# A change to a kernel

A Trainium2 kernel in raw Bass. Each change is traced through the code before it is run; then its result is given, and at the end why.

## The inputs

From the reference program:

~~~python
D_MODEL = 1024
BATCH = 1
SEQ = 256
DEPTH = 2
N_A = DEPTH // 2
N_B = DEPTH - N_A
D_FF = 2816
LRU_WIDTH = D_MODEL
LRU_BLOCKS = 4
LRU_BW = LRU_WIDTH // LRU_BLOCKS
CONV_W = 4
LRU_C = 8.0
N_HEADS = 16
HEAD_DIM = 64
D_ATTN = N_HEADS * HEAD_DIM
Q_BLOCK = 128
EPS = 1e-6
GRID_W = 64
CTX_LEN = 256
FOUR_GROUPS = 4
FOUR_GC = D_MODEL // 8
FOUR_WIDTH = FOUR_GROUPS * FOUR_GC
NA_HEADS = 8
NA_HEAD_DIM = D_MODEL // 16
NA_WIDTH = NA_HEADS * NA_HEAD_DIM
NA_WIN_ROWS = 8
NA_WIN_COLS = 16
POOL_SIZES = (2, 4, 8, 16)
POOL_GC = D_MODEL // len(POOL_SIZES)
MLP_HIDDEN = 4 * D_MODEL
N_MOD = 6
RMS_EPS = 1e-6
N_EVEN = (DEPTH + 1) // 2
N_ODD = DEPTH // 2
_drawn_inputs = setup_inputs
def setup_inputs(seed=0):
    out = dict(first_inputs(seed))
    for name, value in second_inputs(seed + 1).items():
        if name != "x":
            out[name + "_2"] = value
    return out
def setup_inputs(seed=0):
    import zlib
    import numpy as np
    out = dict(_drawn_inputs(seed))
    spreads = {}
    factors = {'ffn1_norm': 8.0,
     'mix_norm': 4.568,
     'a_b_r': 8.0,
     'a_b_i': 8.0,
     'kv_norm': 5.112,
     'k_norm': 8.0,
     'q_norm': 8.0,
     'ffn2_norm': 8.0,
     'norm1_g_2': 7.466,
     'norm2_g_2': 14.7,
     'q_norm_g_2': 24.853,
     'k_norm_g_2': 8.0,
     'rpb_2': 64.0,
     'pool_scale_2': 28.168}
    for name, (base, spread) in spreads.items():
        noise = np.random.default_rng([zlib.crc32(name.encode()), seed]).standard_normal(out[name].shape)
        drawn = base * np.exp(spread * noise) if base else spread * noise
        out[name] = __import__('jax').numpy.asarray(drawn.astype(out[name].dtype))
    for name, factor in factors.items():
        out[name] = (out[name] * factor).astype(out[name].dtype)
    return out
~~~

## The kernel

This version passes the check below. Parts that the changes do not touch are left out, as marked.

~~~python
from contextlib import ExitStack
import numpy as np
from concourse import bass, mybir
F32 = mybir.dt.float32
F32R = mybir.dt.float32r
ALU = mybir.AluOpType
ACT = mybir.ActivationFunctionType
AX_X = mybir.AxisListType.X
P = 128
D = 1024
T = 256
NC = D // P
# ... lines 13 to 17 left out
HD = 64
# ... lines 19 to 21 left out
UNIT = 1024
RING = 8
AHEAD = 6
LAG = 2
GROUPS = [(0, 0), (0, 1), (0, 4), (0, 5), (0, 2), (0, 3), (0, 6), (0, 7), (0, 8), (0, 9), (0, 10), (0, 11)]
# ... lines 27 to 29 left out
CTX_GROUPS = [[0, 1], [4, 5]]
# ... lines 31 to 54 left out
assert UNITS % RING == 0
# ... lines 56 to 73 left out
SPLIT = []
for _c in range(UNITS):
    SPLIT.append((SPLIT[-1] if SPLIT else 0) + (_c not in MOD_UNIT))
# ... lines 77 to 115 left out
class Signals:
    def __init__(self, sem):
# ... lines 118 to 126 left out
        self.hi_ready = sem("hi_ready")
        self.lo_ready = sem("lo_ready")
        self.unit_used = sem("unit_used")
# ... lines 130 to 250 left out
def build(nc, stream, x_in, ctx_in, small, consts, late, poolmat, tab, out):
    with ExitStack() as es:
        def sb(name, cols, dt=F32):
            return es.enter_context(nc.sbuf_tensor(name, [P, cols], dt))
        raw = sb("raw", RING * UNIT)
        w_hi = sb("w_hi", RING * UNIT, F32R)
        w_lo = sb("w_lo", RING * UNIT, F32R)
# ... lines 258 to 273 left out
        u_both, u_hi = u_all[:, :, 0:2 * T], u_all[:, :, T:3 * T]
# ... lines 275 to 310 left out
        def u_lo(k, t0=0, t1=None):
            t1 = t0 + T if t1 is None else t1
            at = 0 if t0 < T else 2 * T
            return u_all[:, k, at + t0:at + t1]
        def half(b):
            return slice(b * 512, (b + 1) * 512)
        def bank2(b):
            return psum[:, b, :].rearrange("p (k t) -> p k t", k=2)
# ... lines 319 to 322 left out
        S = Signals(sem)
        raw_landed = [sem(f"raw_landed{n}") for n in range(RING // 2)]
# ... lines 325 to 327 left out
        def _(sp):
            sp.dma_start(prm[:, :], small).then_inc(S.params_in, 16)
            def load(pair, src, i=0):
                slot = pair % (RING // 2)
                sp.dma_start(raw[:, 2 * slot * UNIT:2 * (slot + 1) * UNIT], src).then_inc(raw_landed[slot], 16)
            for pair in range(RING // 2):
# ... lines 334 to 339 left out
            with sp.Fori(1, UNITS // RING) as i:
                for slot in range(RING // 2):
                    sp.wait_ge(S.lo_ready, RING * i + 2 * slot + 2 - RING)
                    load(slot, stream[i * (RING // 2) + slot])
            sp.wait_ge(S.out_done, 4 * 16)
        @block.gpsimd
        def _(pool):
# ... lines 347 to 364 left out
            def sum_groups(name):
                for g in HOME[name]:
                    l, at = GROUPS[g][0], 4 * GROUPS[g][1]
                    pool.wait_ge(S.lo_ready, last_unit(g) + 1)
                    group_sum(mod_acc[MOD_ACC[g]], S.mod_summed, g + 1, mod[:, l, at:at + 4, 0], S.mod_in, g + 1)
                    for f in range(2):
                        if g == CTX_GROUPS[f][-1]:
                            for n in range(2):
                                at = 4 * GROUPS[CTX_GROUPS[f][n]][1]
                                group_sum(ctx_acc[n], S.ctx_summed, 2 * f + n + 1, mod[:, 0, at:at + 4, 1], S.ctx_mod_in, 2 * f + n + 1)
            pool.wait_ge(S.hi_ready, 4)
# ... lines 376 to 398 left out
        def _(act):
            sc = nc.scalar
            nxt = [0]
            def split_hi(c):
                if c in MOD_UNIT:
                    return
                slot = c % RING
                act.wait_ge(raw_landed[slot // 2], 16 * (c // RING + 1))
                before = [n for n in range(c - RING, -1, -RING) if n not in MOD_UNIT]
                if before:
                    act.wait_ge(S.unit_used, SPLIT[before[0]] + 1)
                u = slice(slot * UNIT, (slot + 1) * UNIT)
                sc.activation(w_hi[:, u], raw[:, u], ACT.Copy).then_inc(S.hi_ready, 1)
# ... lines 412 to 432 left out
            def gain_operand(gain, name, norm=True, early=0, t0=0):
                for b in range(4):
                    x_updated(name, b)
                    for k in (2 * b, 2 * b + 1):
                        sc.activation(u_hi[:, k, t0:t0 + T], x[:, k, :], ACT.Identity, scale=col(gain, k))\
# ... lines 438 to 449 left out
            def normed_operand(n, shift):
                for k in range(NC):
                    act.wait_ge(S.full_ready, NC * n + k + 1)
                    sc.activation(u_hi[:, k, 0:T], ck(buf[3])[:, k, :], ACT.Identity, bias=shift(k))\
                      .then_inc(S.operand_hi, 1)
            def swiglu(name):
# ... lines 456 to 465 left out
                for j in range(FFS - 2):
                    hidden(j, unit_at(name, "down", j) if j >= 2 else 0)
                    pump_to(c0 + RING + j if j < 2 else unit_at(name, "down", j))
# ... lines 469 to 474 left out
            def context_hi(k):
                act.wait_ge(S.ctx_full, k + 1)
                sc.activation(u_hi[:, k, T:2 * T], ck(buf[3])[:, k, :], ACT.Identity, bias=part(0, 0, k, 1))\
                  .then_inc(S.ctx_hi, 1)
            def shift_operand(l):
                sc.activation(u_hi[:, :, T:TS], part(l, 3).unsqueeze(2).broadcast_to([P, NC, 2]), ACT.Copy)\
                  .then_inc(S.shift_hi, 1)
            def mlp_hi(name, gain, b):
                x_updated(name, b)
                for k in (2 * b, 2 * b + 1):
                    sc.activation(u_hi[:, k, 0:T], x[:, k, :], ACT.Identity, scale=ty(gain, k)).then_inc(S.operand_hi, 1)
# ... lines 486 to 488 left out
            def sqrelu(name):
# ... lines 490 to 492 left out
                def pumped(j):
                    return min(unit_at(name, "up", j + 1) + 1 + RING + int(name == "mlp0" and j < MLS - 3), last - 1 - 2 * (j == MLS - 2)) if j + 1 < MLS else last - 1
# ... lines 495 to 507 left out
                for j in range(MLS):
                    hidden(j)
                    if j == 0:
                        pump_to(c0 + RING)
                    elif j == 1:
                        pump_to(c0 + 5 + RING)
                    else:
                        pump_to(pumped(j))
                    if name == "mlp0" and j == 4:
                        sc.activation(u_hi[:, :, TS:TS + 2], part(1, 0).unsqueeze(2).broadcast_to([P, NC, 2]), ACT.Copy)\
                          .then_inc(S.pool_shift_hi, 1)
            def first_hi(b):
                x_updated("start", b)
                for k in (2 * b, 2 * b + 1):
                    sc.activation(u_hi[:, k, 0:T], x[:, k, :], ACT.Identity, scale=col("ffn1_0", k))\
# ... lines 523 to 550 left out
            def xc_hi(b):
                act.wait_ge(S.conv_tap, 2 * (CONV - 1) * (b + 1))
                sc.activation(u_hi[:, 2 * b:2 * b + 2, T:2 * T], xc[:, 2 * b:2 * b + 2, :], ACT.Copy)\
                  .then_inc(S.xc_hi, 1)
            def r_gate(n):
# ... lines 556 to 558 left out
                for k in (2 * n, 2 * n + 1):
                    sc.activation(r[:, k, :], bank2(n)[:, k % 2, :], ACT.Tanh, bias=ty("brh", k), scale=0.5).then_inc(S.r_read, 1)
            def i_gate(n):
                act.wait_ge(S.i_ready, n + 1)
                for k in (2 * n, 2 * n + 1):
                    sc.activation(ig[:, k, :], bank2(n)[:, k % 2, :], ACT.Tanh, bias=ty("bih", k), scale=0.5).then_inc(S.i_read, 1)
# ... lines 565 to 580 left out
            def y_hi(b):
                act.wait_ge(S.lru_y, b + 1)
                sc.activation(u_hi[:, 2 * b:2 * b + 2, 0:T], ck(buf[1])[:, 2 * b:2 * b + 2, :], ACT.Copy)\
# ... lines 584 to 694 left out
            def attended_hi(g):
                act.wait_ge(S.o_ready, g + 1)
                sc.activation(u_hi[:, g, 0:T], psum[:, 5, T:2 * T], ACT.Copy).then_inc(S.operand_hi, 1)
# ... lines 698 to 746 left out
            def four_hi(g):
                act.wait_ge(S.dft3, g + 1)
                sc.activation(u_hi[:, g, 0:T], psum[:, 7, 0:T], ACT.Copy).then_inc(S.operand_hi, 1)
# ... lines 750 to 785 left out
            def na_hi(m):
                act.wait_ge(S.na_o, m + 1)
                sc.activation(u_hi[:, 4 + m, 0:T], bank2(7)[:, m % 2, :], ACT.Copy).then_inc(S.operand_hi, 1)
# ... lines 789 to 838 left out
        def _(dve):
# ... lines 840 to 846 left out
            def split_lo(c):
# ... lines 848 to 850 left out
                dve.wait_ge(S.hi_ready, SPLIT[c])
                u = slice((c % RING) * UNIT, (c % RING + 1) * UNIT)
                ve.tensor_tensor(w_lo[:, u], raw[:, u], w_hi[:, u].bitcast(F32), ALU.subtract).then_inc(S.lo_ready, 1)
# ... lines 854 to 862 left out
            def modulate(c, g, q):
                dve.wait_ge(raw_landed[(c % RING) // 2], 16 * (c // RING + 1))
# ... lines 865 to 874 left out
                w = [raw[:, (c % RING) * UNIT + kk * 512:(c % RING) * UNIT + (kk + 1) * 512] for kk in range(2)]
# ... lines 876 to 913 left out
            def update_x(name, coef=None, banks=range(4)):
                for b in banks:
# ... lines 916 to 919 left out
                    else:
                        for k in (2 * b, 2 * b + 1):
                            ins = ve.scalar_tensor_tensor(x[:, k, :], bank2(b)[:, k % 2, :], coef(k), x[:, k, :],
# ... lines 923 to 984 left out
            def swiglu(name):
                c0, h0 = AT[name], STEPS[name]
                def hidden(j, between=0):
                    dve.wait_ge(S.up_ready, h0 + j + 1)
                    b, both = UP_BANK[j], t2.rearrange("p (k t) -> p k t", k=2)
                    if j < PLAIN:
                        ve.tensor_tensor(both, bank2(b), over2(rstd[:, :]), ALU.mult).then_inc(S.up_scaled, 1)
# ... lines 992 to 1004 left out
                for j in range(FFS - 2):
                    hidden(j, unit_at(name, "down", j) - 1 if j >= 3 else 0)
                    pump_to(c0 + RING + j if j < 2 else unit_at(name, "down", j) - 1)
# ... lines 1008 to 1022 left out
            def add_bias(l, at, end, c=0):
                link(ve.tensor_tensor(mod[:, l, at:end, c], mod[:, l, at:end, c],
                                      prm[:, COL["bmod"] + 48 * l + at:COL["bmod"] + 48 * l + end], ALU.add))
# ... lines 1026 to 1029 left out
            def sqrelu(name):
# ... lines 1031 to 1033 left out
                def pumped(j):
                    return min(unit_at(name, "up", j + 1) + 1 + RING, last - 1 - 2 * (j == MLS - 2)) if j + 1 < MLS else last - 1
                def scaled(j, dst, shift, bank):
                    dve.wait_ge(S.up_ready, h0 + j + 1)
                    ve.tensor_copy(ty(shift, n=2).unsqueeze(2), psum[:, bank:bank + 2, T:T + 1])
                    ve.tensor_tensor(dst.rearrange("p (k t) -> p k t", k=2), psum[:, bank:bank + 2, 0:T],
# ... lines 1040 to 1057 left out
                for j in range(MLS):
                    hidden(j)
                    if j == 0:
                        scaled(2, third, "s_third", 2)
                        pump_to(c0 + RING)
                    elif j == 1:
                        pump_to(c0 + 5 + RING)
# ... lines 1065 to 1094 left out
            for b in range(4):
                acc_ready("rec", b)
                ve.tensor_tensor(pad[:, 2 * b:2 * b + 2, CONV - 1:], bank2(b), over2(rstd[:, :]), ALU.mult)\
                  .then_inc(S.acc_read, 1)
            xc = ck(buf[0])
            def xc_lo(b):
                dve.wait_ge(S.xc_hi, b + 1)
                ve.tensor_tensor(u_lo(slice(2 * b, 2 * b + 2), T), xc[:, 2 * b:2 * b + 2, :],
# ... lines 1103 to 1127 left out
            def read_gate(b):
                acc_ready("gate", b)
                ve.tensor_tensor(ck(buf[1])[:, 2 * b:2 * b + 2, :], bank2(4 + b), over2(rstd[:, :]), ALU.mult)\
# ... lines 1131 to 1142 left out
            def y_lo(b):
                dve.wait_ge(S.operand_hi, NC * OPS["y"] + 2 * b + 2)
                ve.tensor_tensor(u_lo(slice(2 * b, 2 * b + 2)), ck(buf[1])[:, 2 * b:2 * b + 2, :],
# ... lines 1146 to 1274 left out
            def weight_argument(g):
                dve.wait_ge(S.cum_ready, g + 1)
                z = by_head(z_slots[g % 4])
                ve.tensor_tensor(z[:, :, 0:T], z[:, :, 0:T], bank2(4), ALU.subtract)
                ve.tensor_tensor(z[:, :, T:STICK], z[:, :, T:STICK], bank2(5)[:, 0, :].rearrange("p (h c) -> p h c", h=2),
# ... lines 1280 to 1382 left out
            def na_scores(i):
# ... lines 1384 to 1389 left out
                at = (h % 4) * 6 * HD + (2 - 2 * qt) * HD
                t = tabs[h // 4][:, at:at + T]
                bias = bass.AP(t.tensor, t.offset, [t.ap[0], [TABW - at, 2], [1, T]])
                ve.tensor_tensor_reduce(na_slots[i % 4].rearrange("p (k t) -> p k t", k=2), bank2(4 + hh), bias,
# ... lines 1394 to 1400 left out
            def na_lo(m):
                dve.wait_ge(S.operand_hi, NC * OPS["mixed"] + 4 + m + 1)
                ve.tensor_tensor(u_lo(4 + m), bank2(7)[:, m % 2, :], u_hif[:, 4 + m, 0:T],
# ... lines 1404 to 1461 left out
            def scale_z(g):
                dve.wait_ge(S.shift_copied, g // 2 + 1)
                for qt in range(2):
                    ins = ve.scalar_tensor_tensor(ck(buf[3])[:, 2 * g + qt, :], bank2(4 + g)[:, qt, :], tok_scale[:, qt:qt + 1],
# ... lines 1466 to 1492 left out
        def _(pe):
            te = nc.tensor
            def unit_ready(c, i=0):
                pe.wait_ge(S.lo_ready, RING * i + c + 1)
            def operand(name, k):
                pe.wait_ge(S.operand_ready, NC * OPS[name] + k + 1)
            def read(name, b):
                pe.wait_ge(S.acc_read, 4 * RD[name] + b + 1)
            def norm_sum(name):
                n = NRM[name]
                if name in PE_SUMS:
                    for k in range(NC):
                        pe.wait_ge(S.sq_ready, 4 * n + k // 2 + 1)
                        ins = te.matmul(psum[:, NORM_BANK.get(name, 7), 0:T], ones, buf[4][:, k * T:(k + 1) * T], start=k == 0,
                                        stop=k == NC - 1)
                    ins.then_inc(S.ms_psum, 1)
                    return
                if name in POOL_SUMS:
                    pe.wait_ge(S.ctx_ssq, 1)
                else:
                    pe.wait_ge(S.ssq_ready, DVE_SUMS[name] + 1)
                if n == 0:
                    pe.wait_ge(S.consts_in, 16)
                if name == "ctx":
                    pe.wait_ge(S.k_out, 4)
                te.matmul(psum[:, NORM_BANK.get(name, 7), 0:T], ones, buf[4][:, 0:T], start=True, stop=True)\
                  .then_inc(S.ms_psum, 1)
            def product(dst, c, at, hi, lo, first, last, begins=None):
                w = slice((c % RING) * UNIT + at, (c % RING) * UNIT + at + P)
                ins = te.matmul(dst, w_hi[:, w], hi, start=first, stop=False, skip_group_check=True)
                done = int(begun[0] != c) if begins is None else begins
                if done:
                    ins.then_inc(S.unit_used, done)
                    begun[0] = c
                te.matmul(dst, w_hi[:, w], lo, start=False, stop=False, skip_group_check=True)
                return te.matmul(dst, w_lo[:, w], hi, start=False, stop=last, skip_group_check=True)
            begun = [-1]
            def all_k(c, i, dst, w=T):
                unit_ready(c, i)
                for k in range(NC):
                    ins = product(dst, c, k * P, u_hi[:, k, 0:w], u_lo(k) if w == T else m_lo[:, k, 0:w], k == 0, k == NC - 1)
                return ins
            def by_chunk(c, op, dsts, done, w=T, shared=True, between=None):
                unit_ready(c + len(dsts) - 1)
                for k in range(NC):
                    operand(op, k)
                    for s in range(len(dsts)):
                        ins = product(dsts[s], c + s, k * P, u_hi[:, k, 0:w], u_lo(k) if w == T else m_lo[:, k, 0:w],
                                      k == 0 and (s % 2 == 0 or not shared), k == NC - 1,
                                      begins=int(k == (NC - 1 if s else 2 if between else 0)))
                        if k == NC - 1 and s % 2:
                            ins.then_inc(done, 1)
                    if between and k == 1:
                        between()
                begun[0] = c + len(dsts) - 1
            def one_k(c, i, hi, lo, b0, first, last, free=None):
                unit_ready(c, i)
                for n in range(NC):
                    if free and n % 2 == 0:
                        free(n // 2)
                    ins = product(bank2(b0 + n // 2)[:, n % 2, :], c, n * P, hi, lo, first and n % 2 == 0, last)
                    if last and n % 2:
                        ins.then_inc(S.acc_ready, 1)
                return ins
            def project(name, op, b0, free=None, hooks={}, first=0, end=NC, unit0=None):
                for k in range(first, end):
                    operand(op, k)
                    one_k((AT[name] if unit0 is None else unit0) + k - first, 0, u_hi[:, k, 0:T], u_lo(k), b0, k == 0, k == NC - 1,
                          free if k == 0 else None)
                    if k in hooks:
                        hooks[k]()
            def diagonal_block(c, n, b0, t0, done, begins=None):
                if n % 2 == 0:
                    unit_ready(c)
                for kk in range(2):
                    for mo in range(2):
                        k = 2 * n + kk
                        ins = product(bank2(b0 + n)[:, mo, :], c, ((n % 2) * 4 + kk * 2 + mo) * P,
                                      u_hi[:, k, t0:t0 + T], u_lo(k, t0), kk == 0 and mo == 0, kk == 1,
                                      begins=None if begins is None else begins * (kk == 0 and mo == 0))
                ins.then_inc(done, 1)
            def up(c, i, j, bank, h0):
                if not isinstance(j, int) or j > 2:
                    pe.wait_ge(S.up_scaled, h0 + j - 1)
# ... lines 1577 to 1590 stand in the diff
                    pe.wait_ge(S.up_added, a0 + j - PLAIN - 1)
                else:
                    pe.wait_ge(S.up_scaled, h0 + j - 1)
                wide_k(c, i, bank)
                wide_k(c + 1, i, bank + 1).then_inc(S.up_ready, 1)
            def swiglu(name, norm, free=lambda: None):
                c0, h0, a0 = AT[name], STEPS[name], FFN_AT[name] * (FFS - PLAIN)
                def down(j, slot, c, i=0, first=False, last=False):
                    pe.wait_ge(S.hid_ready, h0 + j + 1)
                    one_k(c, i, ff_hi[:, slot, :], ff_lo[:, slot, :], 0, first, last)
                first = [bank2(UP_BANK[j])[:, n, :] for j in range(2) for n in range(2)]
                if name == "ffn0":
                    by_chunk(c0, name, first[:1], S.up_ready)
                    all_k(c0 + 1, 0, first[1]).then_inc(S.up_ready, 1)
                    up(c0 + 2, 0, 1, UP_BANK[1], h0)
                else:
                    by_chunk(c0, name, first, S.up_ready)
                norm_sum(norm)
                free()
                up(unit_at(name, "up", 2), 0, 2, UP_BANK[2], h0)
                up(unit_at(name, "up", 3), 0, 2, UP_BANK[3], h0)
                pe.wait_ge(S.ms_ready, NRM[norm] + 1)
                down(0, 0, unit_at(name, "down", 0), first=True)
                down(1, 1, unit_at(name, "down", 1))
                for j in range(PLAIN, 10):
                    wide_up(unit_at(name, "up", j), 0, j, UP_BANK[j], h0, a0)
                    down(j - 2, (j - 2) % 4, unit_at(name, "down", j - 2))
                with pe.Fori(0, (FFS - 10) // 4) as i:
                    for s in range(4):
                        j, c = 10 + 4 * i + s, unit_at(name, "up", 10 + s)
                        wide_up(c, 2 * i, j, UP_BANK[10 + s], h0, a0)
                        down(j - 2, s, c + 3, 2 * i)
                down(FFS - 2, (FFS - 2) % 4, end_of(name) - 2)
                down(FFS - 1, (FFS - 1) % 4, end_of(name) - 1, last=True)
            def sqrelu(name, norm, between=None):
                c0, h0 = AT[name], STEPS[name]
                def up_pair(j):
                    c, bank = unit_at(name, "up", j), 4 + 2 * (j % 2) if j != 2 else 2
                    if j > 2:
                        pe.wait_ge(S.up_scaled, h0 + max(j - 1, 3))
                    all_k(c, 0, psum[:, bank, 0:TS], w=TS)
                    all_k(c + 1, 0, psum[:, bank + 1, 0:TS], w=TS).then_inc(S.up_ready, 1)
                def down(j, first=False, last=False):
                    c, par = unit_at(name, "down", j), j % 2
                    pe.wait_ge(S.hid_ready, h0 + j + 1)
                    for n in range(2):
                        ins = one_k(c + n, 0, hid_hi[:, par, n * T:(n + 1) * T], hid_lo[:, par, n * T:(n + 1) * T], 0,
                                    first and n == 0, last and n == 1, third_read if first and n == 0 else None)
                    if first:
                        ins.then_inc(S.first_down, 1)
                def third_read(b):
                    if b == 2:
                        pe.wait_ge(S.up_scaled, h0 + 2)
                pe.wait_ge(S.shift_lo, 1 if name == "mlp0" else 2)
                by_chunk(c0, name, [psum[:, 4 + n, 0:TS] for n in range(3)], S.up_ready, TS, False, between)
                norm_sum(norm)
                all_k(c0 + 3, 0, psum[:, 7, 0:TS], w=TS).then_inc(S.up_ready, 1)
                up_pair(2)
                pe.wait_ge(S.ms_ready, NRM[norm] + 1)
                down(0, first=True)
                down(1)
                for j in range(3, MLS):
                    up_pair(j)
                    down(j - 1)
                down(MLS - 1, last=True)
            swiglu("ffn0", "start")
            project("rec", "mix0", 0, lambda b: read("ffn0", b), hooks={1: lambda: norm_sum("ffn0")})
            pe.wait_ge(S.ms_ready, NRM["ffn0"] + 1)
            def gate_chunk(k, done):
                unit_ready(GATE_UNITS[k])
                for n in range(NC):
                    ins = product(bank2(4 + n // 2)[:, n % 2, :], GATE_UNITS[k], n * P, u_hi[:, k, 0:T], u_lo(k),
                                  k == 0 and n % 2 == 0, k == NC - 1, begins=done * (n == 0))
                    if k == NC - 1 and n % 2:
                        ins.then_inc(S.acc_ready, 1)
            def r_block(n, done):
                pe.wait_ge(S.xc_lo, n + 1)
                read("rec", n)
                diagonal_block(R_UNITS[n // 2], n, 0, T, S.r_ready, done)
            def i_block(n, done):
# ... lines 1671 to 1686 left out
            unit_ready(GATE_UNITS[7])
            for n in range(NC):
                for k in (6, 7):
                    ins = product(bank2(4 + n // 2)[:, n % 2, :], GATE_UNITS[k], n * P, u_hi[:, k, 0:T], u_lo(k),
# ... lines 1691 to 1697 left out
            def token_product(dst, c, at, k, tt, first, last, t0=0):
                w, t = slice((c % RING) * UNIT + at, (c % RING) * UNIT + at + 512), slice(t0 + tt * P, t0 + (tt + 1) * P)
                ins = te.matmul(dst, u_hi[:, k, t], w_hi[:, w], start=first, stop=False)
# ... lines 1701 to 1703 left out
                te.matmul(dst, u_hi[:, k, t], w_lo[:, w], start=False, stop=False)
                return te.matmul(dst, u_lo(k, t.start, t.stop), w_hi[:, w], start=False, stop=last)
            def project_tokens(name, b0, free, hooks):
                for k in range(NC):
                    operand("kv", k)
                    unit_ready(AT[name] + k)
# ... lines 1710 to 1717 left out
            def scale_columns():
                pe.wait_ge(S.kv_scale, 1)
                for m, src in enumerate((rstd[:, 0:P], rstd[:, P:T], ms[:, 0:P], ms[:, P:T])):
                    ins = te.matmul(psum[:, 7, KCOL + 2 * m:KCOL + 2 * m + 2], src, ident[:, 0:2], start=m == 0, stop=True,
                                    skip_group_check=True)
                ins.then_inc(S.k_cols, 1)
            def turn_keys():
                for b in range(4):
                    read("k", 2 if b < 2 else 3)
                    for m in range(4):
                        chunk, tt = 2 * b + m // 2, m % 2
                        ins = te.transpose(psum[:, b, m * P:(m + 1) * P], buf[0][:, tt * D + chunk * P:tt * D + (chunk + 1) * P],
# ... lines 1730 to 1736 left out
            def q_unit(u, kks=(0, 1)):
                h, c = u // 4, AT["q"] + u
                unit_ready(c)
# ... lines 1740 to 1745 left out
            def turn_queries(h):
                for b in range(2):
                    pe.wait_ge(S.q_scaled, 2 * h + 2)
                    for m in range(4):
                        chunk, tt = 2 * b + m // 2, m % 2
                        ins = te.transpose(psum[:, 2 * h + b, m * P:(m + 1) * P], q_tok[h][tt][:, chunk * P:(chunk + 1) * P],
# ... lines 1752 to 1758 left out
            for tt in range(2):
                ins = te.matmul(psum[:, 7, KCOL + 2 * tt:KCOL + 2 * tt + 2], eps_ms[:, tt * P:(tt + 1) * P], ident[:, 0:2],
                                start=tt == 0, stop=True, skip_group_check=True)
# ... lines 1762 to 1767 left out
            def scores(g):
# ... lines 1769 to 1771 left out
                for h in range(2):
                    p0 = HD * h
                    te.matmul(psum[:, 6 + h, 0:T], kt_[p0:p0 + HD, g, 0:P], qt_[p0:p0 + HD, g, :], start=True, stop=True)
                for h in range(2):
                    p0 = HD * h
                    ins = te.matmul(psum[:, 6 + h, T:STICK], kt_[p0:p0 + HD, g, P:T], qt_[p0:p0 + HD, g, P:T],
                                    start=True, stop=True)
                ins.then_inc(S.z_ready, 1)
            def sums_after(g):
# ... lines 1781 to 1784 left out
                te.matmul(bank2(4), tri, s[:, :, 0:T], start=True, stop=False, skip_group_check=True)
                te.matmul(bank2(4)[:, :, P:T], ones, s[:, :, T:STICK], start=False, stop=True, skip_group_check=True)
                if g:
                    operand("att", g - 1)
                te.matmul(psum[:, 5, 0:T].rearrange("p (h c) -> p h c", h=2), tri, s[:, :, T:STICK], start=True, stop=True,
                          skip_group_check=True).then_inc(S.cum_ready, 1)
            def attend(g):
                pe.wait_ge(S.w_ready, g + 1)
                for part_, (v0, at, end) in enumerate(((0, 0, T), (D, T, STICK))):
                    for h in range(2):
                        p0, f = HD * h, (2 * g + h) * HD
                        w = z_slots[g % 4][:, h * STICK + at:h * STICK + end]
                        ins = te.matmul(psum[p0:p0 + HD, 5, T + part_ * P:2 * T], buf[2][:, v0 + f:v0 + f + HD], w,
                                        start=part_ == 0, stop=part_ == 1, skip_group_check=True)
                ins.then_inc(S.o_ready, 1)
            def out_products(k, blocks):
                c = AT["wo"] + k
                unit_ready(c)
                for n in blocks:
                    ins = product(bank2(n // 2)[:, n % 2, :], c, n * P, u_hi[:, k, 0:T], u_lo(k),
# ... lines 1805 to 1833 left out
            unit_ready(AT["k2"] + 3)
            for tt in range(2):
                for k in range(NC):
                    at = ((AT["k2"] + k // 2) % RING) * UNIT + (k % 2) * 512
                    w, t, dst = slice(at, at + 512), slice(T + tt * P, T + (tt + 1) * P), psum[:, 4 + tt, :]
                    te.matmul(dst, u_hi[:, k, t], w_hi[:, w], start=k == 0, stop=False)
                    te.matmul(dst, u_hi[:, k, t], w_lo[:, w], start=False, stop=False)
                    ins = te.matmul(dst, u_lo(k, t.start, t.stop), w_hi[:, w], start=False, stop=k == NC - 1)
# ... lines 1842 to 1850 left out
            def turn_keys2():
                read("k2", 3)
                for m in range(4):
                    for j in range(4):
                        at = (j + 2) % 4 * P
                        ins = te.transpose(psum[:, 4 + m, at:at + P], buf[4][:, j * 512 + m * P:j * 512 + (m + 1) * P], ident)
                    ins.then_inc(S.k2_turned, 1)
            def turn_queries2():
                pe.wait_ge(S.q2_scaled, 2)
                pe.wait_ge(S.dft1_out, 4)
                for b in range(2):
                    for m in range(4):
                        chunk, tt = 2 * b + m // 2, m % 2
                        at = 1024 + tt * 512 + chunk * P
                        ins = te.transpose(psum[:, 4 + b, m * P:(m + 1) * P], buf[0][:, at:at + P], ident)
                    ins.then_inc(S.q2_turned, 1)
            dftc = buf5[:, 1024:1024 + 2 * P]
            def token_dft(g):
# ... lines 1869 to 1874 left out
                for qt in range(2):
                    at = qt * 512
                    ins = te.matmul(psum[:, 4 + g % 2, :], buf[4][:, at + g * P:at + (g + 1) * P],
                                    buf5[:, at:at + 512], start=qt == 0, stop=qt == 1)
                ins.then_inc(S.dft1, 1)
            def channel_dft(g):
# ... lines 1881 to 1884 left out
                te.matmul(psum[:, 6, 0:T], dftc[:, 0:P], ab[:, 0:T], start=True, stop=False)
                te.matmul(psum[:, 6, 0:T], dftc[:, P:2 * P], ab[:, T:2 * T], start=False, stop=True)\
                  .then_inc(S.dft2, 1)
            def group_product(g):
# ... lines 1889 to 1892 left out
                unit_ready(c)
# ... lines 1894 to 1896 left out
            def na_scores(p):
# ... lines 1898 to 1902 left out
                for hh in range(2):
                    p0 = HD * hh
                    ins = te.matmul(psum[:, 4 + hh, :], q2[p0:p0 + HD, m, qt * P:(qt + 1) * P], k2[p0:p0 + HD, m, :],
# ... lines 1906 to 1908 left out
            for k in range(NC):
                c = AT["f2"] + k // 2
                if k % 2 == 0:
                    unit_ready(c)
# ... lines 1913 to 1918 left out
            for k in range(NC):
                c = AT["q2"] + k // 2
                if k % 2 == 0:
                    unit_ready(c)
# ... lines 1923 to 1929 left out
            for k in range(NC):
                c = AT["v2"] + k // 2
                if k % 2 == 0:
                    unit_ready(c)
# ... lines 1934 to 1960 left out
            def na_turn(i):
# ... lines 1962 to 1967 left out
                for kt in range(4):
                    ins = te.transpose(psum[:, 6, kt * P:(kt + 1) * P], s[:, kt * P:(kt + 1) * P], ident)
                ins.then_inc(S.na_t, 1)
            def na_attend(m):
# ... lines 1972 to 1974 left out
                for kt in range(4):
                    for hh in range(2):
                        p0, f = HD * hh, (2 * m + hh) * HD
                        w = pt[hh].rearrange("p (k q) -> p k q", k=4)
                        ins = te.matmul(bank2(7)[p0:p0 + HD, m % 2, :], vt[:, kt, f:f + HD], w[:, kt, :],
                                        start=kt == 0, stop=kt == 3, skip_group_check=True)
                ins.then_inc(S.na_o, 1)
            def mix_products(k, blocks):
                operand("mixed", k)
                c = AT["woe"] + k
                unit_ready(c)
                for n in blocks:
# ... lines 1987 to 1991 left out
                    ins = product(bank2(n // 2)[:, n % 2, :], c, n * P, u_hi[:, k, 0:T], u_lo(k),
# ... lines 1993 to 2009 left out
            def pool_block(dst, g, at, hi, lo, first):
                c = AT["pool"] + g // 2
                w = slice((c % RING) * UNIT + ((g % 2) * 4 + at * 2) * P, (c % RING) * UNIT + ((g % 2) * 4 + at * 2 + 2) * P)
                ins = te.matmul(dst, hi, w_hi[:, w], start=first, stop=False, skip_group_check=True)
                te.matmul(dst, lo, w_hi[:, w], start=False, stop=False, skip_group_check=True)
                return ins, te.matmul(dst, hi, w_lo[:, w], start=False, stop=at == 1, skip_group_check=True)
            def pool_channels(g):
                if g % 2 == 0:
                    unit_ready(AT["pool"] + g // 2)
                for kk in range(2):
                    k = 2 * g + kk
                    operand("pool", k)
                    for qt in range(2):
                        t = slice(qt * P, (qt + 1) * P)
                        ins, _ = pool_block(bank2(4 + g)[:, qt, :], g, kk, u_hi[:, k, t], m_lo[:, k, t], kk == 0 and qt == 0)
                        if g == 0 and kk == 0 and qt == 0:
                            ins.then_inc(S.unit_used, 1)
            def pool_shift(g):
                for kk in range(2):
                    k = 2 * g + kk
                    hi, lo = (u[:, k, TS:TS + 1].broadcast_to([P, P]) for u in (u_hi, m_lo))
                    ins, end = pool_block(bank2(2 + g // 2)[:, g % 2, :], g, kk, hi, lo, kk == 0 and g % 2 == 0)
# ... lines 2032 to 2035 left out
            def token_sums():
                pe.wait_ge(S.tok_ssq, 1)
                for qt in range(2):
                    ins = te.matmul(psum[:, 0, 2 * qt:2 * qt + 2], buf[4][:, qt * P:(qt + 1) * P], ones[:, 0:2], start=qt == 0, stop=True,
                                    skip_group_check=True)
                ins.then_inc(S.tok_psum, 1)
            def pool_tokens(g):
# ... lines 2043 to 2046 left out
                for mo in range(2):
                    for qt in range(2):
                        lo, hi = (P - reach, T) if qt else (0, P + reach)
                        ins = te.matmul(bank2(g)[:, mo, lo:hi], ck(buf[3])[:, 2 * g + qt, mo * P:(mo + 1) * P],
                                        buf[2][:, (4 * qt + g) * T + lo:(4 * qt + g) * T + hi],
                                        start=mo == 0 and qt == 0, stop=qt == 1, skip_group_check=True)
# ... lines 2053 to 2066 left out
def weight_stream(w):
    units = np.zeros((UNITS, P, UNIT), np.float32)
# ... lines 2069 to 2072 left out
    def blocks(m):
        return m.reshape(2, 2, 2, P, 2, P).transpose(0, 3, 1, 2, 4, 5).reshape(2, P, UNIT)
    def halves(m):
        return m.reshape(4, 2, P, 512).transpose(0, 2, 1, 3).reshape(4, P, UNIT)
    mods = w["w_mod_2"].reshape(2, 4, 2, P, 12, 4, P).transpose(0, 4, 1, 3, 2, 6, 5).reshape(-1, P, UNIT)
# ... lines 2078 to 2110 left out
    return units.reshape(UNITS // 2, 2, P, UNIT).transpose(0, 2, 1, 3).reshape(UNITS // 2, P, 2 * UNIT)
# ... lines 2112 to 2157 left out
def bias_windows(rpb):
# ... lines 2159 to 2161 left out
    for c in range(64):
        at = 64 + 15 - c
        rows = wide[:, :, at:at + 64]
# ... lines 2165 to 2185 left out
~~~

## The check

Each version is built for the chip and then run in the instruction-level simulator with its race detector on. The run must end, and the outputs must be finite and agree with the reference within bounds. A version can fail by a data race, a semaphore race, a deadlock, NaN or inf, wrong values, a read of memory that it has not written, or a refusal by the build. The simulator fills memory that was never written with NaN and refuses most reads of bytes that still belong to an earlier tile.

## Change 1, to the kernel above

~~~diff
--- before.py
+++ after.py
@@ -1577,14 +1577,18 @@
                 all_k(c, i, bank2(bank)[:, 0, :])
                 all_k(c + 1, i, bank2(bank)[:, 1, :]).then_inc(S.up_ready, 1)
             def wide_k(c, i, bank):
-                unit_ready(c, i)
+                at = (c % RING) * UNIT
+                pe.wait_ge(S.hi_ready, (RING - 2) * i + SPLIT[c])
                 for k in range(NC):
-                    w = slice((c % RING) * UNIT + k * P, (c % RING) * UNIT + (k + 1) * P)
-                    ins = te.matmul(bank2(bank), w_hi[:, w], u_both[:, k, :], start=k == 0, stop=False, skip_group_check=True)
+                    ins = te.matmul(bank2(bank), w_hi[:, at + k * P:at + (k + 1) * P], u_both[:, k, :], start=k == 0, stop=False,
+                                    skip_group_check=True)
                     if k == 0:
                         ins.then_inc(S.unit_used, 1)
                         begun[0] = c
-                    ins = te.matmul(bank2(bank)[:, 1, :], w_lo[:, w], u_hi[:, k, 0:T], start=False, stop=k == NC - 1, skip_group_check=True)
+                unit_ready(c, i)
+                for k in range(NC):
+                    ins = te.matmul(bank2(bank)[:, 1, :], w_lo[:, at + k * P:at + (k + 1) * P], u_hi[:, k, 0:T], start=False,
+                                    stop=k == NC - 1, skip_group_check=True)
                 return ins
             def wide_up(c, i, j, bank, h0, a0):
                 if not isinstance(j, int) or j > PLAIN + 1:
~~~

### Trace

1. Inventory of the diff, all inside `wide_k(c, i, bank)`.
   - `unit_ready(c, i)` at the top is replaced by `at = (c % RING) * UNIT` and `pe.wait_ge(S.hi_ready, (RING - 2) * i + SPLIT[c])`.
   - The single k loop becomes two: eight `w_hi` by `u_both` products into `bank2(bank)`, then `unit_ready(c, i)`, then eight `w_lo` by `u_hi` products into `bank2(bank)[:, 1, :]`.
   - `unit_used` and `begun[0]` still move at k == 0 of the hi loop. No new buffer or semaphore appears.

2. Does `SPLIT[c]` include unit c itself? `SPLIT.append((SPLIT[-1] if SPLIT else 0) + (_c not in MOD_UNIT))` appends the count after c. The ACT side increments `hi_ready` once per non-mod unit, on the activation that writes `w_hi`. DVE already uses the same threshold, `dve.wait_ge(S.hi_ready, SPLIT[c])`, before reading that `w_hi`. At i = 0 the wait therefore covers the write of unit c.

3. Is the step per trip right? The loop runs (FFS - 10) // 4 trips; with FFS = 2816 / 128 = 22 that is 3, and `2 * i` is passed.
   - `unit_ready` adds RING * 2i = 0, 16, 32, so a trip spans 16 units.
   - A trip has four steps, each with ups at c and c + 1 and a down at `c + 3`. PE consumes 12 units and never touches c + 2.
   - The new wait adds 6 * 2i = 0, 12, 24, which is 12 splits per trip.

4. Could c + 2 be a split unit, making 12 too small? `MOD_UNIT` is defined in lines left out. However, `split_hi` counts `unit_used` against `SPLIT[before[0]] + 1`, and PE increments `unit_used` once per unit consumed: two in `wide_up`, one in `down`. That is 12 per trip, so a split unit at c + 2 would already put those counts out of step. The 12 agrees with the printed consumption: trip 0 waits for SPLIT[c], trip 1 for SPLIT[c] + 12, trip 2 for SPLIT[c] + 24.

5. Python trips for j from PLAIN to 9 pass i = 0, so the threshold is plain `SPLIT[c]` with each step's own c. The FFN names all use absolute unit numbers, and the `hi_ready` count is absolute too.

6. Is `w_lo` read before DVE writes it? `unit_ready(c, i)` stands directly before the lo loop and waits for `lo_ready` at RING * i + c + 1. All eight lo reads follow it.

7. Can an early `unit_used` release a slot still being read? For c + 8, `split_hi` waits for `SPLIT[c] + 1`, which is the first hi matmul of the next consumed unit. PE issues that after all sixteen matmuls of unit c. The Trainium skill's TensorE page says MATMULs start and complete in program order, so both `w_hi` and `w_lo` of c have been read by then.

8. Is DVE's own read of `w_hi` in `split_lo(c)` still ordered before ACT overwrites the slot? The next unit's first matmul follows the lo loop of c, which follows `unit_ready(c, i)`, which waits for the `split_lo(c)` increment. The chain is intact, although the next unit no longer waits for its own lo beforehand. The increment for c itself is one short of that threshold.

9. Did the earlier `lo_ready` wait also protect the PSUM bank? `wide_up` keeps explicit waits: `up_added` at a0 + j - PLAIN - 1 for j > PLAIN + 1, else `up_scaled` at h0 + j - 1. Both name step j - 2, the bank's previous user or a later step. The operand in `u_both` was awaited chunk by chunk in `by_chunk`.

10. Accumulation. The k = 0 hi matmul has `start=True` over the whole 512-column bank, so it clears the bits and sets all columns. The PSUM page has later matmuls add where the bit is set. The lo products go to columns 256 to 511 after the hi products, so only the order of summation changes. `stop` falls on the last lo product, and `skip_group_check=True` stays on both calls.

11. Deadlock? `hi_ready` for c is a prerequisite of `lo_ready` for c, so the new wait is no stronger than the old one. `unit_used` only comes earlier. The returned `ins` is the last lo matmul, so `up_ready` still fires after both halves.

12. Operand forms: the slices match the old `w`, `(RING - 2) * i` is the same kind of expression as `RING * i`, and no use of `w` is left over.

13. Weighing: no fault was found. The riskiest new access is the `w_hi` read before `lo_ready`, closed by the `hi_ready` threshold from steps 2 to 4. The remaining uncertainty is the unprinted `MOD_UNIT`. The forecast is a pass.

Verdict before the run: it passes the check (chance of passing: 92 in 100).

### Result

The version passed the check. It also gave the right result on a Trainium2 chip.

## Why change 1 passed

A near version failed with a data race:

~~~text
RaceCondition: Single-core race (core 0)
READ(w_hi) without proper synchronization with prior op WRITE(w_hi) which is Activation instruction #90, but this READ is only synchronized with Activation instructions through #88.
Prior Instruction I-477 : ACT Activation wait:S[unit_used]>=36 out=[dt.float32r@w_hi_set:[[8192, 128], [1, 1024]]] in=[dt.float32@raw_set:[[8192, 128], [1, 1024]], 0, 1, 0] func=ActivationFunctionType.Copy  update:S[hi_ready]++1
[cut]
~~~

From that version to this one:

~~~diff
--- before.py
+++ after.py
@@ -1579,5 +1579,5 @@
             def wide_k(c, i, bank):
                 at = (c % RING) * UNIT
-                pe.wait_ge(S.hi_ready, SPLIT[c])
+                pe.wait_ge(S.hi_ready, (RING - 2) * i + SPLIT[c])
                 for k in range(NC):
                     ins = te.matmul(bank2(bank), w_hi[:, at + k * P:at + (k + 1) * P], u_both[:, k, :], start=k == 0, stop=False,
~~~

The weak place is the first loop of `wide_k`. It now reads `w_hi` before `unit_ready(c, i)`, so one wait covers those eight reads: `pe.wait_ge(S.hi_ready, (RING - 2) * i + SPLIT[c])`.

The rule comes from the code. `hi_ready` counts only split units, while `lo_ready` is awaited at `RING * i + c + 1`. Inside the `Fori`, `wide_up` passes `2 * i`, so the wait must grow by 6 * 2 = 12 per trip, the number of units PE consumes: two ups and one down in each of four steps.

The near version waited for `SPLIT[c]` with no trip term. After the first trip that count is already reached. Its message says the `w_hi` read was synchronized only through Activation #88, while #90 wrote the slot. The printed part of the message does not name the reading instruction; as the two versions differ only in this wait, and only in trips after the first, it is a hi matmul of `wide_k` in the loop. The old kernel was protected by `unit_ready(c, i)` ahead of all reads.

The `w_lo` reads keep that wait directly before them. Slot reuse holds because `split_hi` waits for `SPLIT[before[0]] + 1`, an increment from the next consumed unit, issued after both loops; the TensorE page says MATMULs complete in program order. The near version on a chip: not run.

The trace in hindsight. Steps 3 and 4 decided it: the trip term was recounted as 0, 12 and 24 against 12 consumed units, which is the term the near version lacked. Step 6 closed the `w_lo` reads and steps 7 and 8 the slot reuse. Step 4 rested partly on `MOD_UNIT`, which is left out, and inferred the 12 from the `unit_used` counts; the pass settles that doubt in the simulator, and the chip gave the right result. Step 9 took the bank's previous user to be step j - 2 or an earlier one, which rests on the unprinted `UP_BANK`.

To carry over. When a wait inside a hardware loop is moved to another semaphore, recount how far that semaphore rises per trip, since a counter that skips some units needs a different trip term from one that counts all of them.
